# A change to a kernel

A Trainium2 kernel in raw Bass. Each change is traced through the code before it is run; then its result is given, and at the end why.

## The inputs

From the reference program:

~~~python
D_MODEL = 1024
BATCH = 1
SEQ = 256
DEPTH = 2
N_MIXERS = 2
N_SSM_LAYERS = (DEPTH + 1) // 2
N_ATTN_LAYERS = DEPTH // 2
RMS_EPS = 1e-6
SSM_GROUP = 16
SSM_GROUPS = D_MODEL // SSM_GROUP
SSM_STATE = 64
STEP_MIN = 1e-3
STEP_MAX = 1e-1
ATTN_HEAD_DIM = 64
ATTN_HEADS = D_MODEL // ATTN_HEAD_DIM
DILATED_GROUPS = ((128, 1), (512, 4), (2048, 16))
N_DIL_GROUPS = len(DILATED_GROUPS)
QKV_COLS = N_DIL_GROUPS * 3 * ATTN_HEADS * ATTN_HEAD_DIM
ATTN_BLOCK = 128
ROPE_THETA = 10000.0
PEER_HEADS = 8
PEER_N_KEYS = 128
PEER_N_EXPERTS = PEER_N_KEYS * PEER_N_KEYS
PEER_KEY_DIM = 256
PEER_HALF = PEER_KEY_DIM // 2
PEER_TOPK = 16
PEER_CHUNK = 128
kernel_name = "hybrid_s5_dilated_attn_peer"
_drawn_inputs = setup_inputs
def setup_inputs(seed: int = 0) -> dict:
    key = jax.random.key(seed)
    ks = jax.random.split(key, 20)
    f32 = jnp.float32
    nrm = jax.random.normal
    nA, nB = N_SSM_LAYERS, N_ATTN_LAYERS
    G, P, H = SSM_GROUPS, SSM_STATE, SSM_GROUP
    x = nrm(ks[0], (BATCH, SEQ, D_MODEL), f32)
    norm_mix = 1.0 + 0.02 * nrm(ks[1], (DEPTH, D_MODEL), f32)
    norm_ffn = 1.0 + 0.02 * nrm(ks[2], (DEPTH, D_MODEL), f32)
    norm_final = 1.0 + 0.02 * nrm(ks[3], (D_MODEL,), f32)
    s5_lam_re = -0.5 + 0.01 * nrm(ks[4], (nA, G, P), f32)
    s5_lam_im = jnp.pi * jnp.arange(P, dtype=f32) + 0.01 * nrm(ks[5], (nA, G, P), f32)
    s5_log_step = jax.random.uniform(ks[6], (nA, G), f32,
                                     minval=math.log(STEP_MIN), maxval=math.log(STEP_MAX))
    s5_b_re = nrm(ks[7], (nA, G, P, H), f32) * (2 * H) ** -0.5
    s5_b_im = nrm(ks[8], (nA, G, P, H), f32) * (2 * H) ** -0.5
    s5_c_re = nrm(ks[9], (nA, G, H, P), f32) * (2 * P) ** -0.5
    s5_c_im = nrm(ks[10], (nA, G, H, P), f32) * (2 * P) ** -0.5
    s5_d = nrm(ks[11], (nA, D_MODEL), f32)
    s5_w_glu = nrm(ks[12], (nA, D_MODEL, 2 * D_MODEL), f32) * D_MODEL ** -0.5
    attn_w_qkv = nrm(ks[13], (nB, D_MODEL, QKV_COLS), f32) * D_MODEL ** -0.5
    attn_w_o = nrm(ks[14], (nB, ATTN_HEADS * ATTN_HEAD_DIM, D_MODEL), f32) * (
        ATTN_HEADS * ATTN_HEAD_DIM) ** -0.5
    peer_w_q = nrm(ks[15], (DEPTH, D_MODEL, PEER_HEADS * PEER_KEY_DIM), f32) * D_MODEL ** -0.5
    peer_sub_keys = nrm(ks[16], (DEPTH, PEER_HEADS, 2, PEER_N_KEYS, PEER_HALF), f32) * PEER_HALF ** -0.5
    peer_u = nrm(ks[17], (DEPTH, PEER_N_EXPERTS, D_MODEL), f32) * D_MODEL ** -0.5
    peer_v = nrm(ks[18], (DEPTH, PEER_N_EXPERTS, D_MODEL), f32) * PEER_HEADS ** -0.5
    return {"x": x, "norm_mix": norm_mix, "norm_ffn": norm_ffn, "norm_final": norm_final,
            "s5_lam_re": s5_lam_re, "s5_lam_im": s5_lam_im, "s5_log_step": s5_log_step,
            "s5_b_re": s5_b_re, "s5_b_im": s5_b_im, "s5_c_re": s5_c_re, "s5_c_im": s5_c_im,
            "s5_d": s5_d, "s5_w_glu": s5_w_glu, "attn_w_qkv": attn_w_qkv, "attn_w_o": attn_w_o,
            "peer_w_q": peer_w_q, "peer_sub_keys": peer_sub_keys, "peer_u": peer_u,
            "peer_v": peer_v}
def setup_inputs(seed=0):
    import zlib
    import numpy as np
    out = dict(_drawn_inputs(seed))
    spreads = {}
    factors = {}
    for name, (base, spread) in spreads.items():
        noise = np.random.default_rng([zlib.crc32(name.encode()), seed]).standard_normal(out[name].shape)
        drawn = base * np.exp(spread * noise) if base else spread * noise
        out[name] = __import__('jax').numpy.asarray(drawn.astype(out[name].dtype))
    for name, factor in factors.items():
        out[name] = (out[name] * factor).astype(out[name].dtype)
    return out
~~~

## The kernel

This version passes the check below. Parts that the changes do not touch are left out, as marked.

~~~python
from collections import namedtuple
from contextlib import ExitStack
import numpy as np
import concourse.bass as bass
from concourse import mybir
F32 = mybir.dt.float32
U32 = mybir.dt.uint32
ALU = mybir.AluOpType
ACT = mybir.ActivationFunctionType
AX = mybir.AxisListType
P = 128
D = 1024
SEQ = 256
NC = SEQ // P
KT = D // P
EPS = 1e-6
GROUPS, STATE, GH = 64, 64, 16
PAIRS = GROUPS // 2
PPT = PAIRS // KT
HEADS, DH = 16, 64
DILATED = ((128, 1), (512, 4), (2048, 16))
NG = len(DILATED)
PH, NKEYS, TOPK = 8, 128, 16
QUARTERS = 4
QH, QHP = PH // QUARTERS, 2 * PH // QUARTERS
QSTEPS = QH * TOPK
HP = 2 * PH
STEPS = PH * TOPK
RING = 8
PAIRS_G = STEPS // 2
QUAD = 4
TG = P // QUAD
QUADS = STEPS // QUAD
QPQ = QUADS // QUARTERS
BLOCK = 512
NH = HEADS // 2
NEG = -3.0e38
MASKED = -8.0e30
TWO_PI = 6.283185
HALF_PI = 1.5707963
ROUND = 12582912.0
GLU, WQ0, ITEMS0 = 0, 4, 8
WT0 = 2
QKV, WO, WQ1, ITEMS1 = 0, 18, 20, 24
C_ID, C_RAMP, C_IOTA, C_COS, C_SIN, C_REP, C_ALL = 0, 128, 256, 272, 400, 528, 656
M_AT = (0, NG * P)
M_ALL = NG * P + NG * 2 * P
A_WORDS = 15872
TopK = namedtuple("TopK", "stop itop itopf best pos posi posj posij posf gsum grec found gex S2 cand eq")
def item(layer, c, i):
    if layer == 0:
        return i - WQ0 if c == 0 else WT0 + i
    return WT0 + ITEMS0 + ITEMS1 * c + i
def norm_event(layer, c, ffn):
    return 4 * layer + 2 * c + ffn
def build(nc, x, gains, lam, b_in, c_out, d_skip, w_glu, w_qkv, w_o, w_q, keys, experts, consts,
          masks, out):
    ctx = ExitStack()
    with ctx:
        def sb(name, shape, dt=F32):
            return ctx.enter_context(nc.sbuf_tensor(name, shape, dt))
        def sem(name):
            return ctx.enter_context(nc.semaphore(name))
        X = sb("X", [P, NC, D])
        H = sb("H", [P, D])
        Hrep = sb("Hrep", [P, QUAD, D])
        hT = sb("hT", [P, KT, P])
        gT = sb("gT", [P, KT, P])
        gains_at = [sb("gain_mix", [P, D]), sb("gain_ffn", [P, D])]
        keysT = sb("keysT", [P, HP, NKEYS])
        wt = sb("wt", [P, 2, KT, BLOCK])
        ringmem = sb("ringmem", [P, RING * 2 * D])
        area = sb("area", [P, A_WORDS])
        con = sb("con", [P, C_ALL])
        sel = sb("sel", [P, 2, QSTEPS])
# ... lines 76 to 79 left out
        S = sb("S", [P, 2, 2, TG])
# ... lines 81 to 84 left out
        round_off = sb("round_off", [P, 1])
# ... lines 86 to 90 left out
        ps = ctx.enter_context(nc.psum_tensor("ps", [P, 8, 512], F32))
# ... lines 92 to 96 left out
        def banks(a, b):
            return ps[:, a:b, :].rearrange("p b n -> p (b n)")
        def view(t, at, *shape):
            n = int(np.prod(shape))
            v = t[:, at:at + n]
            if len(shape) == 2:
                v = v.rearrange("p (a b) -> p a b", a=shape[0])
            if len(shape) == 3:
                v = v.rearrange("p (a b c) -> p a b c", a=shape[0], b=shape[1])
            return v
        def spread(ap, axis, shape):
            return ap.unsqueeze(axis).to_broadcast(shape)
        cosT = view(area, 0, PAIRS, P)
        sinT = view(area, 4096, PAIRS, P)
        WB = view(area, 8192, KT, 2, P)
        CW = view(area, 10240, PAIRS, 2, 32)
        T1, T2, T3, P1, P2, P3, P4 = [view(area, 12288 + 512 * i, PPT, P) for i in range(7)]
        mag, z0re, z0im = [zs[:, i, :] for i in range(3)]
        hflat = Hrep[:, :, :].rearrange("p j d -> p (j d)")
        T4 = P1
        MG = [view(area, 12288 + 512 * i, PPT, P) for i in (4, 5)]
        ZR, ZI = [view(hflat, 512 * i, PPT, P) for i in range(2)]
        Q1, Q2, Q3, Q4 = [view(hflat, 2048 + 512 * i, PPT, P) for i in range(4)]
        sig = view(area, 12288, D)
        craw = view(ringmem, 0, 2, PAIRS, GH)
        tmpc = view(ringmem, 1024, 2, PAIRS, GH)
        small = view(ringmem, 2048, 20, PAIRS)
        wq_ring = [view(ringmem, 4096 * i, KT, BLOCK) for i in (2, 3)]
        wglu = [wt[:, 1]] + [view(ringmem, 4096 * i, KT, BLOCK) for i in (1, 2, 3)]
        (lre, lim, step, xr, turn, whole, frac, sn, cs, lbre, lbim, dn, rdn, ta, tb, cre, cim,
         absf) = [small[:, i, :] for i in (0, 1, 3, 4, 5, 6, 7, 8, 9, 10, 11, 12, 13, 14, 15, 16, 17, 18)]
        gflat = gT[:, :, :].rearrange("p k t -> p (k t)")
        qT = view(area, 14336, 2, QHP, P)
        qs = sb("qs", [P, 512])
        def top_k_places(small, big):
            best, pos, posi, posj = [view(small, 192 + 32 * i, QH, TOPK) for i in range(4)]
            return TopK(stop=view(small, 0, QHP, TOPK), itop=view(small, 64, QHP, TOPK).bitcast(U32),
                        itopf=view(small, 128, QHP, TOPK), best=best, pos=pos.bitcast(U32),
                        posi=posi.bitcast(U32), posj=posj.bitcast(U32),
                        posij=view(small, 256, 2, QSTEPS).bitcast(U32),
                        posf=view(small, 320, 2 * QSTEPS), gsum=view(small, 416, QH),
                        grec=view(small, 418, QH), found=view(small, 420, 2, QSTEPS),
                        gex=view(small, 384, QH, TOPK), S2=view(big, 0, QHP, NKEYS),
                        cand=view(big, 512, QH, TOPK * TOPK), eq=big)
        late = wt[:, 1].rearrange("p k n -> p (k n)")
        late_scores = [view(late, 1024 + 512 * i, QHP, NKEYS) for i in range(2)]
        places = top_k_places(qs, gflat)
        late_places = top_k_places(late[:, 2048:2560], late)
        def top_k_at(ph, i):
            return late_places if ph == 0 and i >= 2 else places
        MS = view(qs, 0, PPT, P)
        K0 = view(area, 0, NG, 8, P)
        V0 = view(area, 3072, NG, D)
        K1 = view(area, 6144, NG, 4, P)
        V1 = view(area, 7680, NG, BLOCK)
        QT = view(area, 9216, NG, 4, P)
        RA = view(area, 10752, BLOCK)
        RB = view(area, 11264, BLOCK)
        RR = [view(area, 11776 + BLOCK * i, BLOCK) for i in range(2)]
        SS = [view(area, 10752 + 768 * i, 768) for i in range(2)]
        PT = [view(area, 12288 + 768 * i, 768) for i in range(2)]
        mask = view(area, 13824, 2 * NG * P)
        O = view(area, 14592, D)
        ring = view(ringmem, 0, RING, 2 * D)
        Hodd = view(area, 6144, 2, D)
        def hrep(phase, j):
            return Hodd[:, j, :] if phase % 2 and j < 2 else Hrep[:, j, :]
        x_in = [sem(f"x_in{c}") for c in range(NC)]
        con_in = sem("con_in")
        ramp_in = sem("ramp_in")
        h_half = sem("h_half")
        half_turned = sem("half_turned")
        half_copied = sem("half_copied")
        lam_in = sem("lam_in")
        craw_in = sem("craw_in")
        skip_in = sem("skip_in")
        zeroed = sem("zeroed")
        wb_in = sem("wb_in")
        gain_in = [sem("gain_mix_in"), sem("gain_ffn_in")]
        keys_in = sem("keys_in")
        mask_in = sem("mask_in")
        w_in = [sem(f"w_in{k}") for k in range(2)]
        glu_in = [sem(f"glu_in{i}") for i in range(4)]
        glu_used = sem("glu_used")
# ... lines 181 to 243 left out
        p_ready = sem("p_ready")
        p_turned = sem("p_turned")
        pT_copied = sem("pT_copied")
        pv_done = sem("pv_done")
        o_scaled = sem("o_scaled")
        o_turned = sem("o_turned")
        oT_ready = sem("oT_ready")
        wo_done = sem("wo_done")
        out_ready = sem("out_ready")
        out_done = sem("out_done")
        block = ctx.enter_context(nc.Block())
        class Gather:
            def __init__(self, slot):
                self.slot, self.done = slot, 0
            def at(self, phase, n):
                if phase is None:
                    return
                end = STEPS * phase + 2 * min(n, PAIRS_G)
                while self.done < end:
                    self.slot(self.done)
                    self.done += 1
        def event(ph, i, heads=(0, QH)):
            if ph == 0 and i == 0:
                return heads[1]
            last_phase = ph == 2 * NC - 1 and (i > 0 or heads[1] > 1)
            return QUARTERS * ph + i + 2 + last_phase
        FIRST = [(0, 0, (h, h + 1)) for h in range(QH)]
        LAST = [(2 * NC - 1, 0, (h, h + 1)) for h in range(QH)]
        BANKS0 = (5, 6, 7, 4)
        PARTS0_AT = (4, 5, 6, 7, 9, 13, 17, 21, 25, 27, 30, 34)
        S5_AT = 10, 14, 19, 23, 28, 32, 37, 41, 46
        ON_POOL = {5: 1, 6: 1}
        ACT_TURNS = 3
        SPREAD_TO = (2, 3, 2, 3, 2, 3, 4, 2)
        SPREAD_BEHIND = (None, None, 0, 1, 2, 3, None, 4)
        TOPK_PARTS = 4
        GLU_AT, NORM1_AT, WQ_AT = 46, 51, 54
        QKV_AT = 3, 27
        PARTS_AT = (1, 3, 4, 5, 7, 8, 9, 10, 11, 13, 14, 15)
        HEADS_AT = 17
        HALF_AT = 21
        WO_AT = 49
        HEAD_PARTS = (58, 58, 59, 59), (60, 60, 61, 61)
        HEAD_GATE = 59, 61
        LATE_AT = None, (1, 2, 4), (6, 8, 10), (14, 16, 18)
        LAST_PARTS = (None, None, None, None, 5, 7, 9, 11, 14, 17, 20, 23, 25, 28, 31, 34)
        LAST_NORM = 40
        @block.sync
        def _(sp):
            def load_gain(n):
                which = n % 2
                sp.dma_start(gains_at[which][:, :],
                             gains[n:n + 1, :].to_broadcast([P, D])).then_inc(gain_in[which], 16)
            def load_keys(layer):
                sp.dma_start(keysT[:, :, :], keys[layer]).then_inc(keys_in, 16)
            sp.dma_start(small[:, 0:3, :], lam).then_inc(lam_in, 16)
            sp.dma_start(con[:, 0:C_IOTA], consts[:, 0:C_IOTA]).then_inc(ramp_in, 16)
            sp.dma_start(X[:, 0, :], x[0:P, :]).then_inc(x_in[0], 16)
            load_gain(0)
            sp.dma_start(WB.rearrange("p a b c -> p (a b c)"), b_in).then_inc(wb_in, 16)
            sp.dma_start(craw[:, :, :, :], c_out).then_inc(craw_in, 16)
            sp.dma_start(con[:, C_IOTA:C_ALL], consts[:, C_IOTA:C_ALL]).then_inc(con_in, 16)
            sp.dma_start(skip[:, :], d_skip).then_inc(skip_in, 16)
            sp.dma_start(X[:, 1, :], x[P:2 * P, :]).then_inc(x_in[1], 16)
            def weights(layer, c, first, last):
                for i in range(first, last):
                    n = item(layer, c, i)
                    if layer == 0:
                        src = w_glu[i] if i < WQ0 else w_q[0, i - WQ0]
                    elif i < WO:
                        src = w_qkv[i]
                    elif i < WQ1:
                        src = w_o[i - WO]
                    else:
                        src = w_q[1, i - WQ1]
                    if n == 1:
                        sp.wait_ge(glu_used, 2)
                    if n >= 2:
                        sp.wait_ge(w_used, n - 1)
                    sp.dma_start(wt[:, n % 2].rearrange("p k n -> p (k n)"), src).then_inc(w_in[n % 2], 16)
            def next_gain(e, n):
                sp.wait_ge(normed, e + 1)
                load_gain(n)
            for i in range(4):
                sp.dma_start(wglu[i].rearrange("p k n -> p (k n)"), w_glu[i]).then_inc(glu_in[i], 16)
            weights(0, 0, 4, 5)
            load_gain(1)
            load_keys(0)
            weights(0, 0, 5, 6)
            sp.wait_ge(glu_used, 4)
            for i in range(2):
                sp.dma_start(wq_ring[i].rearrange("p k n -> p (k n)"), w_q[0, 2 + i]).then_inc(wq_in[i], 16)
            weights(0, 1, 0, 1)
            next_gain(norm_event(0, 1, 0), 2)
            sp.wait_ge(idx_ready, event(0, QUARTERS - 1))
            weights(0, 1, 1, 8)
            next_gain(norm_event(0, 1, 1), 3)
            for c in range(NC):
                weights(1, c, 0, 8)
                sp.wait_ge(score_done, event(1 + c, QUARTERS - 1))
                if c == 0:
                    load_keys(1)
                n = NG * P * (c + 1)
                sp.dma_start(mask[:, 0:n], masks[:, M_AT[c]:M_AT[c] + n]).then_inc(mask_in, 16)
                weights(1, c, 8, ITEMS1)
            next_gain(norm_event(1, 1, 0), 4)
            for c in range(NC):
                sp.wait_ge(out_ready, c + 1)
                sp.dma_start(out[c * P:(c + 1) * P, :], H[:, :]).then_inc(out_done, 16)
            sp.wait_ge(out_done, 16 * NC)
        @block.tensor
        def _(pe):
            def slot(s):
                u, second = divmod(s, 2)
                if not second:
                    return
                phase, at = divmod(s, STEPS)
                n, j = divmod(at, QUAD)
                pe.wait_ge(s_ready, u + 1)
                if n == 0 and phase:
                    pe.wait_ge(peer_done, phase)
                for half in range(2):
                    for i in range(2):
                        t = j - 1 + i
                        last = pe.matmul(ps[TG * t:TG * (t + 1), half, :], S[:, u % 2, i, :],
                                         ring[:, (2 * u + i) % RING, D + half * 512:D + (half + 1) * 512],
                                         start=(n == 0), stop=(n == QUADS - 1), skip_group_check=True)
                last.then_inc(v_pe, 1)
            g = Gather(slot)
            def spread_block(phase, u, bank, behind):
                j, half = divmod(u, 2)
                rows_j = slice(TG * j, TG * (j + 1))
                if behind is not None:
                    pe.wait_ge(hrep_ready, 2 * QUAD * phase + behind + 1)
                pe.matmul(ps[:, bank, :], rep[rows_j, :], H[rows_j, half * 512:(half + 1) * 512],
                          start=True, stop=True, skip_group_check=True).then_inc(h_spread, 1)
            def spread_first():
                pe.wait_ge(normed, norm_event(0, 0, 1) + 1)
                for u in range(2 * QUAD):
                    spread_block(0, u, u % 4, u - 4 if u >= 4 else None)
            def spread_next(phase, blocks):
                for u in blocks:
                    if SPREAD_TO[u] == 4:
                        pe.wait_ge(best_ready, event(phase, 0))
                    spread_block(phase, u, SPREAD_TO[u], SPREAD_BEHIND[u])
            def phase_end(phase):
                g.at(phase, PAIRS_G - 2)
                spread_next(phase + 1, (4, 5))
                g.at(phase, PAIRS_G - 1)
                spread_next(phase + 1, (6,))
                g.at(phase, PAIRS_G)
                spread_next(phase + 1, (7,))
            def turn(src, event):
                pe.wait_ge(normed, event + 1)
                for k in range(KT):
                    last = pe.transpose(ps[:, 2 + k // 4, (k % 4) * P:(k % 4 + 1) * P],
                                        src[:, k * P:(k + 1) * P], ident)
                last.then_inc(turned, 1)
            def turn_halves(src, event, use):
                for half in range(2):
                    if half == 0:
                        pe.wait_ge(h_half, use + 1)
                    else:
                        pe.wait_ge(normed, event + 1)
                    for k in range(4 * half, 4 * half + 4):
                        last = pe.transpose(ps[:, 2 + half, (k % 4) * P:(k % 4 + 1) * P],
                                            src[:, k * P:(k + 1) * P], ident)
                    if half == 0:
                        last.then_inc(half_turned, 1)
                last.then_inc(turned, 1)
            def project(n, bank, act):
                pe.wait_ge(w_in[n % 2], 16 * (n // 2 + 1))
                for k in range(KT):
                    last = pe.matmul(ps[:, bank, :], act[:, k, :], wt[:, n % 2, k, :], start=(k == 0),
                                     stop=(k == KT - 1))
                last.then_inc(w_used, 1)
            def project_turned(n, bank, second_half=None, parts=(0, 1, 2, 3), done=None, w=None,
                               opens=True, ends=True):
                if w is None:
                    pe.wait_ge(w_in[n % 2], 16 * (n // 2 + 1))
                    w = wt[:, n % 2]
                for k in range(KT):
                    if k == KT // 2 and second_half is not None:
                        pe.wait_ge(hT_ready, second_half + 1)
                    for m in parts:
                        last = pe.matmul(ps[:, bank, m * P:(m + 1) * P], w[:, k, m * P:(m + 1) * P],
                                         hT[:, k, :], start=(opens and k == 0 and m == parts[0]),
                                         stop=(k == KT - 1), skip_group_check=True)
                if ends:
                    last.then_inc(done or w_used, 1)
            def peer_scores(gphase, layer, c, at_norm, at_wq):
                e, ph = norm_event(layer, c, 1), NC * layer + c
                g.at(gphase, at_norm + 2)
                turn(H, e)
                if ph == 2 * NC - 1:
                    last_first_scores(gphase, ph, e, at_wq)
                    return
                for i in range(QUARTERS + 1):
                    g.at(gphase, at_wq + i)
                    if i == 0:
                        pe.wait_ge(hT_ready, e + 1)
                    if i < 2:
                        spread_next(ph, (2 * i, 2 * i + 1))
                    if i < QUARTERS:
                        project_turned(item(layer, c, (WQ0, WQ1)[layer] + i), 4 + i)
                    if i == 1:
                        pe.wait_ge(keys_in, 16 * (layer + 1))
                    if i >= 1:
                        score_quarter(ph, i - 1)
            def last_first_scores(gphase, ph, e, at_wq):
                n = item(1, NC - 1, WQ1)
                g.at(gphase, at_wq)
                pe.wait_ge(hT_ready, e + 1)
# ... lines 457 to 465 left out
            def score_quarter(ph, i, heads=(0, QH)):
                pe.wait_ge(q_copied, event(ph, i, heads))
                bank = 4 + i + (heads == (1, 2))
                for m in range(2 * heads[0], 2 * heads[1]):
                    last = pe.matmul(ps[:, bank, m * P:(m + 1) * P], qT[:, i % 2, m, :],
                                     keysT[:, QHP * i + m, :], start=True, stop=True,
                                     skip_group_check=True)
                last.then_inc(score_done, 1)
            def last_scores():
                for i in range(1, QUARTERS):
                    n = item(1, NC - 1, WQ1 + i)
                    for half in range(2):
                        g.at(2 * NC - 1, LATE_AT[i][half])
                        if i == 1 and half == 0:
                            pe.wait_ge(best_ready, event(2 * NC - 1, 0))
                        project_turned(n, 4 + i, parts=(2 * half, 2 * half + 1), opens=(half == 0),
                                       ends=(half == 1))
                    g.at(2 * NC - 1, LATE_AT[i][2])
                    score_quarter(2 * NC - 1, i)
            def s5_bu(c, k):
                u = KT * c + k
                if k >= 1:
                    pe.wait_ge(bu_used, u)
                if k == KT // 2:
                    pe.wait_ge(hT_ready, norm_event(0, c, 0) + 1)
                for r in range(2):
                    for q in range(PPT):
                        quad = slice(32 * q, 32 * (q + 1))
                        last = pe.matmul(ps[:, 4 + q, r * P:(r + 1) * P], WB[quad, k, r, :],
                                         hT[quad, k, :], start=True, stop=True, skip_group_check=True)
                last.then_inc(bu_ready, 1)
            def open_y():
                pe.transpose(ps[:, 2, 0:P], ident, ident).then_inc(y_open, 1)
            def s5_y(c, k):
                u = KT * c + k
                pe.wait_ge(prod_ready, u + 1)
                if c == 0 and k in ON_POOL:
                    pe.wait_ge(pool_prod, k - min(ON_POOL) + 1)
                if k == 0 and c == 0:
                    pe.wait_ge(cw_ready, 4)
                pe.wait_ge(y_base, u + 1)
                p1, p2, p3, p4 = (Q1, Q2, Q3, Q4) if c == 0 else (P1, P2, P3, P4)
                for i, (w, m) in enumerate(((0, p1), (0, p3), (1, p2), (1, p4))):
                    for q in range(PPT):
# ... lines 510 to 532 left out
            def glu_rest(k):
                return pe.matmul(ps[:, 4, 0:P], gT[:, k, :], wglu[1][:, k, 384:512], start=(k == 0),
                                 stop=(k == KT - 1), skip_group_check=True)
            def first_scores():
                e = norm_event(0, 0, 1)
                turn_halves(H, e, 1)
                pe.wait_ge(half_copied, 2)
                def score(count, bank, i, parts=(0, 1, 2, 3)):
                    pe.wait_ge(q_copied, count)
                    for m in parts:
                        last = pe.matmul(ps[:, bank, m * P:(m + 1) * P], qT[:, i % 2, m, :],
                                         keysT[:, QHP * i + m, :], start=True, stop=True,
                                         skip_group_check=True)
                    last.then_inc(score_done, 1)
# ... lines 547 to 602 left out
            def attn_turn(n):
                m = 2 * (n // 3) + n % 3
                pe.wait_ge(roped, m + 1)
                if m >= 2:
                    pe.wait_ge(qk_copied, m - 1)
                for j in range(4):
                    last = pe.transpose(ps[:, 4 + m % 2, j * P:(j + 1) * P],
                                        RR[m % 2][:, j * P:(j + 1) * P], ident)
                last.then_inc(qk_turned, 1)
# ... lines 612 to 624 left out
            def attn_pt(c, half, h):
                u = HEADS * c + NH * half + h
                pe.wait_ge(p_ready, u + 1)
                if u:
                    pe.wait_ge(pT_copied, u)
                for j in range(NG * (c + 1)):
                    last = pe.transpose(ps[:, 5 + j // 4, (j % 4) * P:(j % 4 + 1) * P],
                                        SS[u % 2][:, j * P:(j + 1) * P], ident)
                last.then_inc(p_turned, 1)
# ... lines 634 to 707 left out
        def _(act):
            steps = [0]
            def link(ins):
                steps[0] += 1
                ins.then_inc(act_step, 1)
                act.wait_ge(act_step, steps[0])
            def slot(s):
                u, second = divmod(s, 2)
                if not second:
                    return
                phase, at = divmod(s, STEPS)
                n, j = divmod(at, QUAD)
                if at % QSTEPS == 1:
                    act.wait_ge(idx_ready, event(phase, at // QSTEPS, (0, 1)))
                if phase in (0, 2 * NC - 1) and at == QSTEPS // QH + 1:
                    act.wait_ge(idx_ready, event(phase, 0))
                if u >= 2:
                    act.wait_ge(v_pe, u - 1)
                for i in range(2):
                    last = act.activation(S[:, u % 2, i, :], own, ACT.Copy,
                                          scale=lay[:, phase % NC, 1, j - 1 + i, n:n + 1])
                last.then_inc(gated, 1)
                act.wait_ge(dots_ready, u + 1)
                act.activation(gelus[:, u % 2, :], dots[:, u % 2, :],
                               ACT.Gelu_apprx_tanh).then_inc(gelu_ready, 1)
                act.wait_ge(gated, u + 1)
                act.wait_ge(gelu_ready, u + 1)
                for i in range(2):
                    last = act.activation(S[:, u % 2, i, :], S[:, u % 2, i, :], ACT.Copy,
                                          scale=gelus[:, u % 2, i:i + 1])
                last.then_inc(s_ready, 1)
            g = Gather(slot)
            def copy_block(phase, u, bank):
                j, half = divmod(u, 2)
                act.wait_ge(h_spread, 2 * QUAD * phase + u + 1)
                act.copy(hrep(phase, j)[:, half * 512:(half + 1) * 512], ps[:, bank, :]).then_inc(hrep_ready, 1)
            def spread_h():
                for u in range(2 * QUAD):
                    copy_block(0, u, u % 4)
            def copy_next(phase, blocks):
                for u in blocks:
                    copy_block(phase, u, SPREAD_TO[u])
            def phase_end(phase):
                g.at(phase, PAIRS_G)
                act.wait_ge(dots_ready, PAIRS_G * (phase + 1))
                copy_next(phase + 1, (4, 5, 6))
                g.at(phase + 1, 1)
                copy_next(phase + 1, (7,))
            def root(e):
                act.wait_ge(var_ready, e + 1)
                act.activation(stat[:, 2:3], stat[:, 1:2], ACT.Sqrt).then_inc(root_ready, 1)
            def copy_turn(dst, src_ready, count, done):
                act.wait_ge(src_ready, count)
                act.copy(dst[:, :, :].rearrange("p k t -> p (k t)"), banks(2, 4)).then_inc(done, 1)
            def copy_half(half, event, use):
                if half == 0:
                    act.wait_ge(half_turned, use + 1)
                    act.copy(hT[:, 0:4, :].rearrange("p k t -> p (k t)"), ps[:, 2, :]).then_inc(half_copied, 1)
                else:
                    act.wait_ge(turned, event + 1)
                    act.copy(hT[:, 4:8, :].rearrange("p k t -> p (k t)"), ps[:, 3, :]).then_inc(hT_ready, 1)
            def peer_scores(gphase, layer, c, at_norm, at_wq):
                e, ph = norm_event(layer, c, 1), NC * layer + c
                g.at(gphase, at_norm + 1)
# ... lines 772 to 784 left out
            def last_first_gates(gphase, ph, at_wq):
                for h in range(QH):
# ... lines 787 to 789 left out
                    else:
                        act.wait_ge(w_used, item(1, NC - 1, WQ1) + 1)
                    act.copy(qT[:, 0, 2 * h:2 * h + 2].rearrange("p k t -> p (k t)"),
                             ps[:, 4 + h, 2 * h * P:(2 * h + 2) * P]).then_inc(q_copied, 1)
# ... lines 794 to 797 left out
            def copy_query(ph, i, n):
                act.wait_ge(w_used, n + 1)
                if i >= 2:
                    act.wait_ge(score_done, event(ph, i - 2))
                act.copy(qT[:, i % 2].rearrange("p k t -> p (k t)"),
                         ps[:, 4 + i, :]).then_inc(q_copied, 1)
# ... lines 804 to 826 left out
            def last_gates():
                ph = 2 * NC - 1
                for n in range(PAIRS_G):
                    g.at(ph, n)
                    for i in range(1, QUARTERS):
                        if n == LATE_AT[i][1] + 1:
                            copy_query(ph, i, item(1, NC - 1, WQ1 + i))
                        if n == LAST_PARTS[TOPK_PARTS * i + TOPK_PARTS - 1]:
                            gate_quarter(ph, i)
                    if n == LAST_NORM:
                        root(8)
# ... lines 838 to 850 left out
            def spread_mag(k):
                if k >= 2:
                    act.wait_ge(zi_ready, k - 1)
                act.copy(MG[k % 2][:, :, 1:P], mag[:, PPT * k:PPT * (k + 1)].unsqueeze(2).to_broadcast(
                    [P, PPT, P - 1])).then_inc(mg_ready, 1)
            def table(k):
                q = slice(PPT * k, PPT * (k + 1))
                if k == 0:
                    act.wait_ge(tab_dve, 1)
                else:
                    act.wait_ge(tab_pool, k)
                link(act.activation(cosT[:, q, :], sinT[:, q, :], ACT.Abs))
                act.activation(cosT[:, q, :], cosT[:, q, :], ACT.Sin, bias=half_pi[:, 0:1], scale=-TWO_PI)
                act.activation(sinT[:, q, :], sinT[:, q, :], ACT.Sin, scale=TWO_PI).then_inc(tab_act, 1)
            def place_c():
                for w, scale in enumerate((1.0, -1.0)):
                    act.wait_ge(c_ready, w + 1)
                    for a in range(2):
                        half = slice(STATE * a, STATE * (a + 1))
                        act.activation(CW[half, :, w, GH * a:GH * (a + 1)], tmpc[half, w], ACT.Copy,
                                       scale=scale).then_inc(cw_ready, 1)
            def base_y(c, k):
                act.activation(ps[:, 2, 0:P], hT[:, k, :], ACT.Copy,
                               scale=skip[:, k:k + 1]).then_inc(y_base, 1)
            def gelu_y(c, k):
                u = KT * c + k
                act.wait_ge(y_ready, u + 1)
                act.activation(gT[:, k, :], ps[:, 2, 0:P], ACT.Gelu_apprx_tanh).then_inc(y_gelu, 1)
                if k + 1 < KT:
                    act.wait_ge(y_gelu, u + 1)
                    base_y(c, k + 1)
            def spread_step(k):
                if k:
                    act.wait_ge(scanned, k)
                act.copy(MS[:, :, 1:P], mag[:, PPT * k:PPT * (k + 1)].unsqueeze(2).to_broadcast(
                    [P, PPT, P - 1])).then_inc(ms_ready, 1)
            def first_layer0():
# ... lines 888 to 919 left out
                root(norm_event(0, 1, 0))
                def copy_q(i, bank, parts=slice(0, QHP)):
                    act.copy(qT[:, i % 2, parts].rearrange("p k t -> p (k t)"),
                             ps[:, bank, P * parts.start:P * parts.stop]).then_inc(q_copied, 1)
                act.wait_ge(first_q, 1)
                copy_q(0, 4, slice(0, 2))
                act.wait_ge(z0_ready, KT)
                spread_h()
                gate_quarter(*FIRST[0])
                act.wait_ge(w_used, item(0, 0, WQ0) + 1)
                copy_q(0, BANKS0[0], slice(2, 4))
                gate_quarter(*FIRST[1])
# ... lines 932 to 937 left out
                g.at(0, 3)
                act.wait_ge(w_used, item(0, 0, WQ0 + 1) + 1)
                act.wait_ge(score_done, 4)
                copy_q(1, BANKS0[1])
# ... lines 942 to 948 left out
            def layer0(gphase, c):
# ... lines 950 to 965 left out
                g.at(gphase, GLU_AT + 4)
                act.wait_ge(w_used, item(0, c, GLU + 4))
                act.activation(sig, banks(6, 8), ACT.Sigmoid).then_inc(sig_ready, 1)
                peer_scores(gphase, 0, c, NORM1_AT, WQ_AT)
            def exp_p(c, half, h):
                u, n = HEADS * c + NH * half + h, NG * P * (c + 1)
                act.wait_ge(nmx_ready, u + 1)
                act.activation(SS[u % 2][:, 0:n], SS[u % 2][:, 0:n], ACT.Exp, bias=nmx[:, u:u + 1],
                               scale=DH ** -0.5, accum_out=den[:, u:u + 1]).then_inc(p_ready, 1)
            def copy_pt(c, half, h):
                u, n = HEADS * c + NH * half + h, NG * P * (c + 1)
                act.wait_ge(p_turned, u + 1)
                if u >= 2:
                    act.wait_ge(pv_done, u - 1)
                act.copy(PT[u % 2][:, 0:n], banks(5, 7)[:, 0:n]).then_inc(pT_copied, 1)
            def layer1(gphase, c):
# ... lines 982 to 984 left out
                for half in range(2):
                    base = QKV_AT[half]
                    for j in range(9 + 3):
# ... lines 988 to 991 left out
                        if j >= 1 and j <= 9 and (j - 1) % 3 == 2:
                            act.wait_ge(w_used, item(1, c, QKV + 9 * half + j))
                            gr = (j - 1) // 3
                            dst = V0[:, gr, half * BLOCK:(half + 1) * BLOCK] if c == 0 else V1[:, gr, :]
                            act.copy(dst, ps[:, 2 + (j - 1) % 2, :]).then_inc(acc_v, 1)
                        if j >= 3 and (j - 3) % 3 < 2:
                            gr, k = divmod(j - 3, 3)
                            m = 6 * (2 * c + half) + 2 * gr + k
                            act.wait_ge(qk_turned, m + 1)
                            dst = (QT[:, gr] if k == 0 else
                                   K0[:, gr, 4 * half:4 * half + 4, :] if c == 0 else K1[:, gr])
                            act.copy(dst.rearrange("p m t -> p (m t)"), ps[:, 4 + m % 2, :]).then_inc(qk_copied, 1)
                    base = HEADS_AT + HALF_AT * half
                    if half == 0:
# ... lines 1006 to 1047 left out
            def link(ins):
                steps[0] += 1
                ins.then_inc(pool_step, 1)
                pool.wait_ge(pool_step, steps[0])
            def turns(k):
                q, shape = slice(PPT * k, PPT * (k + 1)), [P, PPT, P]
                pool.tensor_tensor(sinT[:, q, :], spread(ramp, 1, shape), spread(frac[:, q], 2, shape),
                                   ALU.mult).then_inc(x_ready, 1)
            def part_of_turn(k):
                q = slice(PPT * k, PPT * (k + 1))
                if k > ACT_TURNS:
                    pool.wait_ge(x_ready, k - ACT_TURNS)
                pool.wait_ge(whole_ready, k)
                pool.tensor_tensor(sinT[:, q, :], sinT[:, q, :], cosT[:, q, :],
                                   ALU.subtract).then_inc(tab_pool, 1)
            def c_planes_re():
                pool.wait_ge(craw_in, 16)
                pool.wait_ge(coef_ready, 1)
                shape = [P, PAIRS, GH]
                re, im = spread(cre, 2, shape), spread(cim, 2, shape)
                pool.tensor_tensor(tmpc[:, 0], craw[:, 0], re, ALU.mult)
                link(pool.tensor_tensor(tmpc[:, 1], craw[:, 1], im, ALU.mult))
            def c_planes_im():
                shape = [P, PAIRS, GH]
                re, im = spread(cre, 2, shape), spread(cim, 2, shape)
                pool.tensor_tensor(tmpc[:, 0], tmpc[:, 0], tmpc[:, 1], ALU.subtract).then_inc(c_ready, 1)
                pool.wait_ge(c_ready, 1)
                pool.tensor_tensor(tmpc[:, 1], craw[:, 0], im, ALU.mult)
                pool.wait_ge(prod_ready, 1)
                link(pool.tensor_tensor(craw[:, 1], craw[:, 1], re, ALU.mult))
                pool.tensor_tensor(tmpc[:, 1], tmpc[:, 1], craw[:, 1], ALU.add).then_inc(c_ready, 1)
            def products(k):
                co, si = [t[:, PPT * k:PPT * (k + 1), :] for t in (cosT, sinT)]
                if ON_POOL[k] == 2:
                    pool.tensor_tensor(Q2, si, ZR, ALU.mult)
                pool.tensor_tensor(Q4, co, ZI, ALU.mult).then_inc(pool_prod, 1)
                pool.wait_ge(pool_prod, k - min(ON_POOL) + 1)
            def last_state(k):
                q, end = slice(PPT * k, PPT * (k + 1)), slice(P - 1, P)
                pool.tensor_tensor(z0re[:, q].unsqueeze(2), Q1[:, :, end], Q3[:, :, end], ALU.add)
                pool.tensor_tensor(z0im[:, q].unsqueeze(2), Q2[:, :, end], Q4[:, :, end],
                                   ALU.add).then_inc(z0_ready, 1)
# ... lines 1090 to 1122 left out
        def _(v):
            steps = [0]
            def link(ins):
                steps[0] += 1
                ins.then_inc(dve, 1)
                v.wait_ge(dve, steps[0])
            def slot(s):
                u, second = divmod(s, 2)
                phase, at = divmod(s, STEPS)
                n, j = divmod(at, QUAD)
                c, b, i = phase % NC, u % 2, s % RING
                if not second:
                    if at % QSTEPS == 0:
                        v.wait_ge(idx_ready, event(phase, at // QSTEPS, (0, 1)))
                    if u >= 2:
                        v.wait_ge(gelu_ready, u - 1)
                if n == 0:
                    v.wait_ge(hrep_ready, 2 * QUAD * phase + 2 * j + 2)
                v.wait_ge(landed[i], 16 * (s // RING + 1))
                last = v.tensor_tensor_reduce(ring[:, i, 0:D], ring[:, i, 0:D], hrep(phase, j),
                                              1.0, 0.0, ALU.mult, ALU.add, dots[:, b, second:second + 1])
                if not second:
                    return
                last.then_inc(dots_ready, 1)
            g = Gather(slot)
            def peer_end(phase):
                c = phase % NC
                g.at(phase, PAIRS_G)
                if phase + 1 < 2 * NC:
                    g.at(phase + 1, 1)
                v.wait_ge(v_pe, PAIRS_G * (phase + 1))
                v.tensor_tensor(X[:, c, :], X[:, c, :], banks(0, 2), ALU.add).then_inc(peer_done, 1)
            def norm_sum(c):
                link(v.tensor_tensor_reduce(gflat, X[:, c, :], X[:, c, :], 1.0, 0.0, ALU.mult,
                                            ALU.add, stat[:, 0:1]))
                v.tensor_scalar(stat[:, 1:2], stat[:, 0:1], 1.0 / D, EPS, ALU.mult,
                                ALU.add).then_inc(var_ready, 1)
            def norm_scale(c, e, done, h_free, count):
                which = e % 2 if e < 8 else 0
                v.wait_ge(root_ready, e + 1)
                link(v.reciprocal(stat[:, 3:4], stat[:, 2:3]))
                v.wait_ge(gain_in[which], 16 * (min(e, 8) // 4 + 1))
                if count:
                    v.wait_ge(h_free, count)
                v.scalar_tensor_tensor(out=H[:, :], in0=X[:, c, :], scalar=stat[:, 3:4],
                                       in1=gains_at[which][:, :], op0=ALU.mult, op1=ALU.mult).then_inc(done, 1)
            def norm(gphase, start, c, e, done, h_free, count):
                norm_sum(c)
                g.at(gphase, start + 1)
                norm_scale(c, e, done, h_free, count)
# ... lines 1173 to 1185 left out
            def s5_lambda():
                v.wait_ge(lam_in, 16)
                v.wait_ge(lam_act, 1)
                v.tensor_tensor(xr, lre, step, ALU.mult).then_inc(lam_dve, 1)
                link(v.tensor_tensor(turn, lim, step, ALU.mult))
                link(v.tensor_scalar(turn, turn, 1.0 / (2.0 * np.pi), None, ALU.mult))
                link(v.tensor_scalar(whole, turn, ROUND, -ROUND, ALU.add, ALU.add))
                v.tensor_tensor(frac, turn, whole, ALU.subtract).then_inc(lam_dve, 1)
                v.wait_ge(lam_dve, 2)
            def s5_tables():
                v.wait_ge(ramp_in, 16)
                for k in range(1):
                    q = slice(PPT * k, PPT * (k + 1))
                    shape = [P, PPT, P]
                    link(v.tensor_tensor(sinT[:, q, :], spread(ramp, 1, shape),
                                         spread(frac[:, q], 2, shape), ALU.mult))
                    link(v.tensor_scalar(cosT[:, q, :], sinT[:, q, :], ROUND, -ROUND, ALU.add, ALU.add))
                    v.tensor_tensor(sinT[:, q, :], sinT[:, q, :], cosT[:, q, :],
                                    ALU.subtract).then_inc(tab_dve, 1)
# ... lines 1205 to 1221 left out
            def tile_of(t, k):
                return t[:, PPT * k:PPT * (k + 1), :]
# ... lines 1224 to 1343 left out
            def top_k(gphase, start, ph, i, heads=(0, QH)):
                for part in range(TOPK_PARTS):
                    g.at(gphase, start + part)
                    top_k_part(ph, i, part, heads)
            def top_k_part(ph, i, part, heads=(0, QH)):
                (best_of_halves, sum_pairs, best_of_sums, find_experts)[part](ph, i, heads)
            def best_of_halves(ph, i, heads):
# ... lines 1351 to 1357 left out
                if ph == 0 and i == 0:
                    v.wait_ge(con_in, 16)
                v.wait_ge(score_done, event(ph, i, heads) if ph or i == 0 else event(0, QUARTERS - 1))
                halves = range(2 * heads[0], 2 * heads[1])
                for m in halves:
# ... lines 1363 to 1434 left out
            def other_quarters(ph):
                for i in range(1, QUARTERS):
                    for part in range(TOPK_PARTS):
                        g.at(ph, LAST_PARTS[TOPK_PARTS * i + part])
                        top_k_part(ph, i, part)
            def rope(c, half, j):
                n = 9 * (2 * c + half) + j
                m = 2 * (n // 3) + n % 3
                v.wait_ge(w_used, item(1, c, QKV + 9 * half + j) + 1)
                shape = [P, NH, DH]
                acc, ra, rb, rr = [t.rearrange("p (h e) -> p h e", h=NH)
# ... lines 1446 to 1458 left out
            def attn_mask(c, half, h):
                u, n = HEADS * c + NH * half + h, NG * P * (c + 1)
                v.wait_ge(s_done, u + 1)
                if u >= 2:
                    v.wait_ge(p_turned, u - 1)
                at = (1 - c) * 512 * (u % 2)
                v.tensor_tensor_reduce(SS[u % 2][:, 0:n], banks(2, 4)[:, at:at + n], mask[:, 0:n],
                                       1.0, NEG, ALU.add, ALU.max, mx[:, u:u + 1]).then_inc(s_masked, 1)
                v.wait_ge(s_masked, u + 1)
                v.tensor_scalar(nmx[:, u:u + 1], mx[:, u:u + 1], -(DH ** -0.5), None,
                                ALU.mult).then_inc(nmx_ready, 1)
            def attn_scale(c, half):
                u = HEADS * c + NH * half
                v.wait_ge(pv_done, u + NH)
                v.wait_ge(p_ready, u + NH)
                link(v.reciprocal(rden[:, u:u + NH], den[:, u:u + NH]))
                v.tensor_tensor(O[:, half * BLOCK:(half + 1) * BLOCK].rearrange("p (h e) -> p h e", h=NH),
                                ps[:, 7, :].rearrange("p (h e) -> p h e", h=NH),
                                spread(rden[:, u:u + NH], 2, [P, NH, DH]), ALU.mult).then_inc(o_scaled, 1)
            def layer1(gphase, c):
# ... lines 1479 to 1497 left out
                g.at(gphase, WO_AT + 3)
                v.wait_ge(w_used, item(1, c, WO + 2))
                v.tensor_tensor(X[:, c, :], X[:, c, :], banks(4, 6), ALU.add).then_inc(wo_done, 1)
                v.wait_ge(wo_done, c + 1)
                norm(gphase, WO_AT + 3, c, norm_event(1, c, 1), normed, None, 0)
                if c == 0:
                    top_k(gphase, WO_AT + 9, 2 + c, 0)
                    return
                for h in range(QH):
                    for part in range(TOPK_PARTS):
# ... lines 1508 to 1530 left out
def _constants():
# ... lines 1532 to 1535 left out
    con[:, C_REP:C_REP + P] = np.tile(np.eye(TG), (QUAD, QUAD))
    inv = np.float32(10000.0) ** (-np.arange(DH // 2, dtype=np.float32) / np.float32(DH // 2))
    ang = np.arange(SEQ, dtype=np.float32)[:, None] * inv.astype(np.float32)[None, :]
    for c in range(NC):
        a = np.tile(ang[c * P:(c + 1) * P], (1, 2))
# ... lines 1541 to 1543 left out
    for c in range(NC):
        n = P * (c + 1)
        for g, (window, dilation) in enumerate(DILATED):
            dist = (c * P + np.arange(P))[:, None] - np.arange(n)[None, :]
            seen = (dist >= 0) & (dist <= window) & (dist % dilation == 0)
            masks[:, M_AT[c] + g * n:M_AT[c] + (g + 1) * n] = np.where(seen, 0.0, MASKED)
    return con, masks
def _layout(i):
    con, masks = _constants()
    def by_state(t):
        return t.reshape(PAIRS, 2, STATE).transpose(1, 2, 0).reshape(P, PAIRS)
    step = np.repeat(i["s5_log_step"][0], STATE).reshape(GROUPS, STATE)
    lam = np.stack([by_state(i["s5_lam_re"][0]), by_state(i["s5_lam_im"][0]), by_state(step)], 1)
    b = np.stack([i["s5_b_re"][0], i["s5_b_im"][0]])
    b = b.reshape(2, KT, 8, STATE, GH).transpose(2, 4, 1, 0, 3)
    b_rows = np.zeros((8, GH, KT, 2, 2, STATE), np.float32)
    b_rows[0::2, :, :, :, 0] = b[0::2]
    b_rows[1::2, :, :, :, 1] = b[1::2]
    b = b_rows.reshape(P, KT * 2 * P)
    def by_item(w):
        n = w.shape[1] // BLOCK
        return w.reshape(KT, P, n, BLOCK).transpose(2, 1, 0, 3).reshape(n, P, KT * BLOCK)
    qkv = by_item(i["attn_w_qkv"][0]).reshape(9, 2, P, KT * BLOCK)
    c = np.stack([i["s5_c_re"][0], i["s5_c_im"][0]])
    c = c.reshape(2, PAIRS, 2, GH, STATE).transpose(2, 4, 0, 1, 3).reshape(P, 2, PAIRS, GH)
    return {
        "x": i["x"].reshape(SEQ, D),
        "gains": np.stack([i["norm_mix"][0], i["norm_ffn"][0], i["norm_mix"][1], i["norm_ffn"][1],
                           i["norm_final"]]),
        "lam": lam, "b_in": b, "c_out": c,
        "d_skip": i["s5_d"][0].reshape(KT, P).T,
        "w_glu": by_item(i["s5_w_glu"][0]), "w_o": by_item(i["attn_w_o"][0]),
        "w_qkv": qkv.transpose(1, 0, 2, 3).reshape(2 * 9, P, KT * BLOCK),
        "w_q": np.stack([by_item(w) for w in i["peer_w_q"]]),
        "keys": i["peer_sub_keys"].reshape(2, HP, NKEYS, P).transpose(0, 3, 1, 2),
        "experts0": np.concatenate([i["peer_u"][0], i["peer_v"][0]], axis=1),
        "experts1": np.concatenate([i["peer_u"][1], i["peer_v"][1]], axis=1),
        "consts": con, "masks": masks,
    }
def kernel(**inputs):
    import concourse.bacc as bacc
    from concourse.bass_utils import run_bass_kernel_spmd
    arrays = {k: np.ascontiguousarray(a) for k, a in
              _layout({k: np.asarray(v) for k, v in inputs.items()}).items()}
    nc = bacc.Bacc("TRN2", target_bir_lowering=False, num_devices=1, dynamic_dma_scratch_size=4096)
    ap = {k: nc.dram_tensor(k, a.shape, mybir.dt.from_np(a.dtype), kind="ExternalInput").ap()
          for k, a in arrays.items()}
    out = nc.dram_tensor("out", (SEQ, D), F32, kind="ExternalOutput").ap()
    ap["experts"] = [ap.pop("experts0"), ap.pop("experts1")]
    build(nc, out=out, **ap)
    r = run_bass_kernel_spmd(nc, [arrays], core_ids=[0])
    return r.results[0]["out"].reshape(1, SEQ, D)
~~~

## The check

Each version is built for the chip and then run in the instruction-level simulator with its race detector on. The run must end, and the outputs must be finite and agree with the reference within bounds. A version can fail by a data race, a semaphore race, a deadlock, NaN or inf, wrong values, a read of memory that it has not written, or a refusal by the build. The simulator fills memory that was never written with NaN and refuses most reads of bytes that still belong to an earlier tile.

## Change 1, to the kernel above

~~~diff
--- before.py
+++ after.py
@@ -156,7 +156,8 @@
         SS = [view(area, 10752 + 768 * i, 768) for i in range(2)]
         PT = [view(area, 12288 + 768 * i, 768) for i in range(2)]
         mask = view(area, 13824, 2 * NG * P)
-        O = view(area, 14592, D)
+        O = gflat
+        kept = view(area, 0, KT // 2, BLOCK)
         ring = view(ringmem, 0, RING, 2 * D)
         Hodd = view(area, 6144, 2, D)
         def hrep(phase, j):
@@ -262,6 +263,9 @@
                 while self.done < end:
                     self.slot(self.done)
                     self.done += 1
+        def loads(n):
+            first = item(1, 0, KEPT)
+            return 16 * (n // 2 + 1 + (False and n % 2 == first % 2))
         def event(ph, i, heads=(0, QH)):
             if ph == 0 and i == 0:
                 return heads[1]
@@ -283,6 +287,7 @@
         HEADS_AT = 17
         HALF_AT = 21
         WO_AT = 49
+        KEPT = QKV + 9
         HEAD_PARTS = (58, 58, 59, 59), (60, 60, 61, 61)
         HEAD_GATE = 59, 61
         LATE_AT = None, (1, 2, 4), (6, 8, 10), (14, 16, 18)
@@ -320,7 +325,14 @@
                         sp.wait_ge(glu_used, 2)
                     if n >= 2:
                         sp.wait_ge(w_used, n - 1)
-                    sp.dma_start(wt[:, n % 2].rearrange("p k n -> p (k n)"), src).then_inc(w_in[n % 2], 16)
+                    dst, cut = wt[:, n % 2].rearrange("p k n -> p (k n)"), KT // 2 * BLOCK
+                    if False:
+                        if c == 0:
+                            sp.dma_start(kept.rearrange("p k n -> p (k n)"),
+                                         src[:, 0:cut]).then_inc(w_in[n % 2], 16)
+                        sp.dma_start(dst[:, cut:], src[:, cut:]).then_inc(w_in[n % 2], 16)
+                    else:
+                        sp.dma_start(dst, src).then_inc(w_in[n % 2], 16)
             def next_gain(e, n):
                 sp.wait_ge(normed, e + 1)
                 load_gain(n)
@@ -412,15 +424,17 @@
                         last.then_inc(half_turned, 1)
                 last.then_inc(turned, 1)
             def project(n, bank, act):
-                pe.wait_ge(w_in[n % 2], 16 * (n // 2 + 1))
+                pe.wait_ge(w_in[n % 2], loads(n))
+                halves = False
                 for k in range(KT):
-                    last = pe.matmul(ps[:, bank, :], act[:, k, :], wt[:, n % 2, k, :], start=(k == 0),
+                    w = kept[:, k, :] if halves and k < KT // 2 else wt[:, n % 2, k, :]
+                    last = pe.matmul(ps[:, bank, :], act[:, k, :], w, start=(k == 0),
                                      stop=(k == KT - 1))
                 last.then_inc(w_used, 1)
             def project_turned(n, bank, second_half=None, parts=(0, 1, 2, 3), done=None, w=None,
                                opens=True, ends=True):
                 if w is None:
-                    pe.wait_ge(w_in[n % 2], 16 * (n // 2 + 1))
+                    pe.wait_ge(w_in[n % 2], loads(n))
                     w = wt[:, n % 2]
                 for k in range(KT):
                     if k == KT // 2 and second_half is not None:
@@ -1585,7 +1599,7 @@
     from concourse.bass_utils import run_bass_kernel_spmd
     arrays = {k: np.ascontiguousarray(a) for k, a in
               _layout({k: np.asarray(v) for k, v in inputs.items()}).items()}
-    nc = bacc.Bacc("TRN2", target_bir_lowering=False, num_devices=1, dynamic_dma_scratch_size=4096)
+    nc = bacc.Bacc("TRN2", target_bir_lowering=False, num_devices=1, dynamic_dma_scratch_size=2048)
     ap = {k: nc.dram_tensor(k, a.shape, mybir.dt.from_np(a.dtype), kind="ExternalInput").ap()
           for k, a in arrays.items()}
     out = nc.dram_tensor("out", (SEQ, D), F32, kind="ExternalOutput").ap()
~~~

### Trace

1. Hunks in order.
   - `O` becomes `gflat` (gT, 1024 words) instead of area words 14592..15615. `kept` is a new name for area words 0..2047.
   - `loads(n)` is a new helper giving a wait value for `w_in`.
   - `KEPT = QKV + 9` is a new constant.
   - In `weights`, the load is wrapped in `if False ... else`.
   - `project` waits on `loads(n)` and picks its moving operand through `halves = False`. `project_turned` waits on `loads(n)`.
   - `dynamic_dma_scratch_size` goes from 4096 to 2048.

2. Names and values. `loads` is a closure that reads `KEPT`, which is assigned later in `build`, yet before the engine blocks run, so the first call finds it. `item(1, 0, KEPT)` = 2 + 8 + 0 + 9 = 19. `False and ...` is False and adds 0. For n = 0 the result is 16, for n = 19 it is 16*(9+1) = 160, and for n = 57 (c = 1, last item, 2+8+24+23) it is 16*29 = 464. The old expression gives 16, 160 and 464. The two agree for every n.

3. Load side. The `if False` branch emits nothing, so each item still makes one DMA `sp.dma_start(dst, src).then_inc(w_in[n % 2], 16)`. `dst` is the same 4096-word flattening as before, and `cut` = 4*512 = 2048 is unused. One increment of 16 per item matches the counts of step 2.

4. Projection operand. `halves` is False, so `w = wt[:, n % 2, k, :]` for k = 0, 3 and 7, the same operand as before. `kept` is never written or read, so its overlap with `K0` (area 0..3071) has no effect. Its view asks for 4*512 = 2048 words in shape (4, 512), which is well formed.

5. Legality of the new `O`. `gflat` is a 2-D access pattern [128, 1024] in SBUF, fp32. `attn_scale` writes `O[:, half*BLOCK:(half+1)*BLOCK]`, rearranged to (8, 64), from PSUM bank 7 and `rden`. That is one PSUM input and an SBUF output, so VectorE may do it. PE transposes may read SBUF. Both halves, 0..511 and 512..1023, lie inside gT.

6. Does another writer of gT fall between `attn_scale` and the transposes of O? The visible writers are:
   - `gelu_y` on ScalarE (layer 0),
   - `norm_sum` on VectorE,
   - the top-k scratch `S2`, `cand` and `eq` of `places`.

   The quarters left over from the previous chunk are placed by `PARTS_AT`, 1 through 15. Heads begin at `HEADS_AT` = 17 for half 0 and at 38 for half 1, and the output projection is at 49. Half 0 is scaled only after `pv_done` reaches u + 8, so no earlier than the heads from 17 on. With VectorE issuing in program order, the last top-k part (slot 15) comes before the first write of O. The next gflat writer on VectorE is `norm(... WO_AT + 3 ...)` at 52, and the new top-k starts at 58. The body of `layer1` is partly left out, so the exact call positions rest on these constants.

7. Is slot work interleaved between halves a danger? `slot` on VectorE writes `ring[:, i, 0:D]` and `dots`. The second half's rope uses `RA`, `RB` and `RR` at area 10752..12799. `attn_mask` writes `SS`, `mx` and `nmx`. None of them is gT, so half 0 of O survives from about slot 27 to the turn.

8. Reads of O against later writes. VectorE's residual add waits with `v.wait_ge(w_used, item(1, c, WO + 2))`: for c = 0 that is 2+8+20 = 30, reached only when items 28 and 29, the two output projections, have incremented. PE's transposes of O come earlier in PE order, and matmuls complete in order by the Trainium skill's TensorE page. `wo_done` and then `norm_sum` follow that wait, so overwriting gflat is ordered after PE's reads.

9. Where does the turned O go? The destination of the `oT_ready` copy is left out. If it is hT, nothing overlaps O. If it is gT, the copy would write over O itself; with a copy in the form of `copy_turn`, it waits for the transposes' increment, after every read it overlaps, and the projections then read the copied tile. They finish before the wait of step 8 releases VectorE. A per-half copy would overlap only its own half. Neither destination opens a visible fault.

10. Writes of O against earlier readers. For c = 0, gT was last read by PE in the layer 0, c = 1 GLU. ScalarE's sigmoid waits for that GLU's `w_used`, and the printed norm and top-k uses of gflat come later on VectorE. For c = 1, the prior reader is PE in chunk 0, covered by step 8. Could ScalarE still read top-k scratch? The gate fields `best`, `gex`, `gsum` and `grec` sit in `small` = qs, not in `big` = gflat; `gate_quarter` is left out, but those names place its data in qs. The index fields `found` and `posij` likewise sit in qs.

11. Area after the move. Words 14592..15615 lose O. `qT` (14336..15359) and `mask` (13824..14591) stay where they were with their `score_done` waits untouched. One user leaves and none enters, so no new overlap arises there.

12. Space and scratch. No SBUF tensor grows, and the scratch halves. Is 2048 enough for the expert gathers? The Trainium skill's DMA page gives 16-byte descriptors and 8 data pairs plus a completion descriptor per engine for 128 partitions. Taken as a gather of 128 rows, that is 9*16 = 144 bytes per engine and side, and 8 ring slots in flight come to 1152 bytes. The 8 KiB rows might be split further, and how the builder divides the scratch is not stated by the Trainium skill. The gather code is left out, so this stays a residual risk with no printed fault.

13. Weighing. The weight path reduces to the old instructions and counts. The only real data change is O in gT, written after slot 17 and read before the norm at slot 52. The riskiest access is `attn_scale`'s write into gflat. It closes on `PARTS_AT` ending at 15 against `HEADS_AT = 17` on one side, and on `v.wait_ge(w_used, item(1, c, WO + 2))` before `norm` on the other. The smaller scratch is the remaining unknown. The forecast is a pass.

Verdict before the run: it passes the check (chance of passing: 88 in 100).

### Result

The version passed the check.

## Why change 1 passed

A near version was refused by the build:

~~~text
AssertionError: ran out of SBUF while allocating tensor round_off (dt.float32[128, 1]); need 4B, have 28B (base=229316, top=229344)
  line 1608, in kernel: build(nc, out=out, **ap)
  line 85, in build: round_off = sb("round_off", [P, 1])
  line 61, in sb: return ctx.enter_context(nc.sbuf_tensor(name, shape, dt))
~~~

From that version to this one:

~~~diff
--- before.py
+++ after.py
@@ -46,5 +46,5 @@
 M_AT = (0, NG * P)
 M_ALL = NG * P + NG * 2 * P
-A_WORDS = 16640+1024
+A_WORDS = 15872
 TopK = namedtuple("TopK", "stop itop itopf best pos posi posj posij posf gsum grec found gex S2 cand eq")
 def item(layer, c, i):
@@ -157,7 +157,6 @@
         PT = [view(area, 12288 + 768 * i, 768) for i in range(2)]
         mask = view(area, 13824, 2 * NG * P)
-        Oxx = gflat
-        O = view(area,16640,D)
-        kept = view(area, 14592, KT // 2, BLOCK)
+        O = gflat
+        kept = view(area, 0, KT // 2, BLOCK)
         ring = view(ringmem, 0, RING, 2 * D)
         Hodd = view(area, 6144, 2, D)
@@ -267,5 +266,5 @@
         def loads(n):
             first = item(1, 0, KEPT)
-            return 16 * (n // 2 + 1 + (n >= first and n % 2 == first % 2))
+            return 16 * (n // 2 + 1 + (False and n % 2 == first % 2))
         def event(ph, i, heads=(0, QH)):
             if ph == 0 and i == 0:
@@ -328,5 +327,5 @@
                         sp.wait_ge(w_used, n - 1)
                     dst, cut = wt[:, n % 2].rearrange("p k n -> p (k n)"), KT // 2 * BLOCK
-                    if layer == 1 and i == KEPT:
+                    if False:
                         if c == 0:
                             sp.dma_start(kept.rearrange("p k n -> p (k n)"),
@@ -427,5 +426,5 @@
             def project(n, bank, act):
                 pe.wait_ge(w_in[n % 2], loads(n))
-                halves = n in (item(1, 0, KEPT), item(1, 1, KEPT))
+                halves = False
                 for k in range(KT):
                     w = kept[:, k, :] if halves and k < KT // 2 else wt[:, n % 2, k, :]
@@ -1601,5 +1600,5 @@
     arrays = {k: np.ascontiguousarray(a) for k, a in
               _layout({k: np.asarray(v) for k, v in inputs.items()}).items()}
-    nc = bacc.Bacc("TRN2", target_bir_lowering=False, num_devices=1, dynamic_dma_scratch_size=1024)
+    nc = bacc.Bacc("TRN2", target_bir_lowering=False, num_devices=1, dynamic_dma_scratch_size=2048)
     ap = {k: nc.dram_tensor(k, a.shape, mybir.dt.from_np(a.dtype), kind="ExternalInput").ap()
           for k, a in arrays.items()}
~~~

Two things really change: `O = gflat` and the scratch of 2048. Space decides against the near version, as the build message says: it ran out of SBUF. The message asks for 4 bytes and has 28, so a plain byte count does not explain the refusal. There, `A_WORDS = 16640+1024` gives 17664 words, because `kept` spans words 14592 to 16639 and `O = view(area,16640,D)` ends at 17664. With `A_WORDS = 15872` the area is 1792 words smaller, 7168 bytes per partition. The scratch is 1024 bytes larger. If scratch is charged byte for byte, 6144 bytes net come free, so the near version's 28 bytes at `round_off` become 6172. `qs`, allocated later, takes 2048 of them. Against the kernel before change 1, no tensor grows and the scratch request falls by 2048.

The short area would also hold `O` at its old place, which ends at word 15616; `O = gflat` is not what makes it fit. The move does make gT's order matter. The last leftover top-k part is at slot 15 of `PARTS_AT`, before `HEADS_AT = 17`. `attn_scale` waits for `pv_done`, and `v.wait_ge(w_used, item(1, c, WO + 2))` precedes the `norm` that overwrites gT. The near run stopped in allocation and tests none of this order. `kept` has no accesses, since `if False:` and `halves = False` disable it.

The trace in hindsight. The forecast was right. Steps 6 and 8 decided it, with step 12 for space. Recounted: item 19 waits for 160, item 57 for 464, the residual add for 30, and nine 16-byte descriptors over eight slots are 1152 bytes. Step 6 leaned on constants because calls in `layer1` are left out. Step 9 assumed the form of the unseen `oT_ready` copy, and step 10 inferred the reads of `gate_quarter` from names. The pass settles for the simulator the doubt over 2048 bytes of scratch and shows no race on gT. It does not reveal the copy's destination, and whether 2048 bytes suffice on a chip is not run.

To carry over. When a buffer is moved onto an existing tensor to save SBUF, check the last earlier use and the next writer of that tensor. Then recount the whole allocation in bytes, later tensors and the scratch request included.
